# A change to a kernel

A Trainium2 kernel in raw Bass. Each change is traced through the code before it is run; then its result is given, and at the end why.

## The inputs

From the reference program:

~~~python
D_MODEL = 1024
BATCH = 1
SEQ = 256
DEPTH = 2
DEC_BATCH = 8
DEC_SEQ = 1
PAST_LEN = 2048
PAGE_SIZE = 128
N_EVEN = (DEPTH + 1) // 2
N_ODD = DEPTH // 2
SSD_HEAD_DIM = 64
SSD_HEADS = 16
D_SSD = SSD_HEADS * SSD_HEAD_DIM
SSD_GROUPS = 4
SSD_HEADS_PER_GROUP = SSD_HEADS // SSD_GROUPS
SSD_STATE = 128
SSD_CONV = 4
SSD_CHUNK = 128
SSD_CONV_DIM = D_SSD + 2 * SSD_GROUPS * SSD_STATE
DT_MIN = 0.001
DT_MAX = 0.1
GMLP_CHUNK = 128
GMLP_GROUPS = 8
D_GMLP = D_MODEL
GMLP_GROUP_DIM = D_GMLP // GMLP_GROUPS
IN_DIM = D_SSD + SSD_CONV_DIM + SSD_HEADS + 2 * D_GMLP
MIX_DIM = D_SSD + D_GMLP
D_CONF = D_MODEL
CONF_KERNEL = 31
D_FF = 2816
N_EXPERTS = 8
TOP_K = 2
RMS_EPS = 1e-6
LN_EPS = 1e-5
kernel_name = "hybrid_ssd_gmlp_conformer_moe_step"
~~~

The reference program's inputs, by name, type and shape:

~~~text
x_prompt: float32 [1, 256, 1024]
x_sample: float32 [8, 1, 1024]
state_ssm: float32 [1, 8, 16, 64, 128]
state_ssd_conv: float32 [1, 8, 3, 2048]
state_conf_conv: float32 [1, 8, 30, 1024]
norm_mix_even: float32 [1, 1024]
w_in_even: float32 [1, 1024, 5136]
ssd_conv_w: float32 [1, 4, 2048]
ssd_conv_b: float32 [1, 2048]
ssd_dt_bias: float32 [1, 16]
ssd_a_log: float32 [1, 16]
ssd_d: float32 [1, 16]
ssd_norm: float32 [1, 1024]
gmlp_ln_g: float32 [1, 1024]
gmlp_ln_b: float32 [1, 1024]
gmlp_w_s: float32 [1, 8, 128, 128]
gmlp_b_s: float32 [1, 8, 128]
w_out_even: float32 [1, 2048, 1024]
norm_ffn_even: float32 [1, 1024]
ffn_w_gate: float32 [1, 1024, 2816]
ffn_w_up: float32 [1, 1024, 2816]
ffn_w_down: float32 [1, 2816, 1024]
norm_mix_odd: float32 [1, 1024]
conf_w1: float32 [1, 1024, 2048]
conf_b1: float32 [1, 2048]
conf_dw_w: float32 [1, 31, 1024]
conf_dw_b: float32 [1, 1024]
conf_ln_g: float32 [1, 1024]
conf_ln_b: float32 [1, 1024]
conf_w2: float32 [1, 1024, 1024]
conf_b2: float32 [1, 1024]
norm_ffn_odd: float32 [1, 1024]
moe_router: float32 [1, 1024, 8]
moe_w_gate: float32 [1, 8, 1024, 2816]
moe_w_up: float32 [1, 8, 1024, 2816]
moe_w_down: float32 [1, 8, 2816, 1024]
final_norm: float32 [1024]
~~~

## The kernel

This version passes the check below. Parts that the changes do not touch are left out, as marked.

~~~python
from contextlib import ExitStack
import concourse.bass as bass
from concourse import mybir
F32 = mybir.dt.float32
I32 = mybir.dt.int32
ALU = mybir.AluOpType
ACT = mybir.ActivationFunctionType
AX = mybir.AxisListType
P = 128
D = 1024
DC = D // P
TP = 256
TS = 8
T = TP + TS
BLK = 3
# ... lines 16 to 18 left out
HD = 64
# ... lines 20 to 23 left out
EXP = 8
# ... lines 25 to 50 left out
    for r in range(2):
        for b0, b1 in SEGS:
            nb, q0 = b1 - b0, 0
            while q0 < P:
                j, at = divmod(P * b0 + nb * q0, CUT)
                q1 = min(P, q0 + (CUT - at) // nb)
                out.append((3 * r + j, 0, P, r, P * b0, nb, q0, q1, at))
                q0 = q1
    return out
EXITS = {cap: exits(cap) for cap in (64, 96, P)}
def turns(cap):
    if cap == 64:
        return [(UP_BANKS[64][k], k + 1, 0) for k in range(4)]
    if cap == 96:
        return [(6, 1, 0), (7, 3, 0)] + [(k, 4 + k, 0) for k in range(4)]
    return [(0, 2, 0), (1, 4, 0), (2, 6, 0), (6, 8, 0), (7, 10, 0), (3, 12, 0), (0, 6, 1), (1, 12, 2)]
TURNS = {cap: turns(cap) for cap in (64, 96, P)}
TURNS_FIRST = {64: 2, 96: 3, P: 6}
TURNS_OF_DOWN = {64: (1, 2, 3, 4), 96: (3, 4, 5, 6), P: (5, 5, 6, 8)}
def piece_table():
    cols = [2816] * DOWNS + [D * (b1 - b0) for b0, b1 in SEGS for _ in range(2)]
    placed, last, at = [], [], 0
    for n in cols * EXP:
        at = at if at + n <= RING_COLS else 0
        over = [m for m, (a, b) in enumerate(placed) if a < at + n and at < b]
        last.append(max(over + [len(placed) - RING_PIECES, -1]))
        placed.append((at, at + n))
        at += n
    item = range(PIECES * STATIC, PIECES * EXP)
    within = [max((m - item[0] for m in item if m < n and placed[m][0] < placed[n][1] and placed[n][0] < placed[m][1]),
# ... lines 81 to 87 stand in the diff
FPLAIN = 2
PAIRS = FC - FPLAIN
OUT_SUMS = (("s1", 0), "t1", ("s1", 1), ("s1", 2), ("s3", 0), "t3", ("s2", 0), "t2", "t4", ("s4", 0), ("c11", 0),
            ("c11", 1), ("c11", 2), ("s3", 1), ("s2", 1), ("s4", 1), ("s3", 2), ("s2", 2), ("s4", 2), ("s1", 3),
            ("s3", 3), ("s2", 3), ("s4", 3))
OUT_SUM = {name: n + 1 for n, name in enumerate(OUT_SUMS)}
FSUMS = len(OUT_SUMS)
KEPT = 5
FSIDE = 12
FH = FC // 2
TH = T // 2
KC = 31
PE_CHUNKS = (4, 5, 6, 7)
DVE_CHUNKS = (0, 1, 2, 3)
TAPS_BETWEEN = 15
MEANS_AFTER = ((), (0, 4), (1, 5), (6, 7, 2, 3))
TG = 8
CB = 32
REPL = TP + 4 * (TG - 1)
ITEMS = 1 + EXP * XROUNDS
LOADS = FF // 256
RMS_EPS = 1e-6
LN_EPS = 1e-5
NEG_BIG = -1e30
PARAMS = (("norm_mix_even", 8), ("ssd_conv_b", 16), ("ssd_norm", 8), ("gmlp_ln_g", 8), ("gmlp_ln_b", 8),
          ("norm_ffn_even", 8), ("norm_mix_odd", 8), ("conf_b1", 16), ("conf_dw_b", 8), ("conf_ln_g", 8),
          ("conf_ln_b", 8), ("conf_b2", 8), ("norm_ffn_odd", 8))
COL = {}
for _name, _n in PARAMS:
    COL[_name] = sum(n for _, n in PARAMS[:len(COL)])
# ... lines 118 to 229 left out
        item["gather"] = use(4, 5)
        out.append(item)
    return out
USES = bank_uses()
STEP4 = USES[EXP]["start"][0] - USES[EXP - 1]["start"][0]
STEP5 = USES[EXP]["start"][1] - USES[EXP - 1]["start"][1]
EXIT_BASE = [sum(len(EXITS[SEQ_CAP[k]]) for k in range(s)) for s in range(EXP)]
TURN_BASE = [sum(len(TURNS[SEQ_CAP[k]]) for k in range(s)) for s in range(EXP)]
FULL_BASE = [sum(FULLS[SEQ_CAP[k]] for k in range(s)) for s in range(EXP)]
XEXITS, XTURNS, XFULLS = len(EXITS[SEQ_CAP[STATIC]]), len(TURNS[SEQ_CAP[STATIC]]), FULLS[SEQ_CAP[STATIC]]
def build(nc, i, o):
    TILES = psum_tiles()
    NUM = {name: n for n, (name, _) in enumerate(TILES)}
    RING = 7
    ctx = ExitStack()
    with ctx:
        def sb(name, cols, dt=F32, parts=P):
            return ctx.enter_context(nc.sbuf_tensor(name, [parts, cols], dt))
        sems = {}
        def sem(name):
            if name not in sems:
                sems[name] = ctx.enter_context(nc.semaphore(name))
            return sems[name]
        for _, drained in TILES:
            for s, _ in drained:
                sem(s)
        both = sb("both", 32256 + 20800)
        big = both[:, 0:32256]
        ring = big[:, 0:24576]
        sBC = big[0:TS, 25600:26624]
        bstile = big[:, 26624:27648]
        XTt = big[:, 27648:29760]
        Ht = big[:, 29760:31872]
        upper = big[:, 31872:32000]
        supper = big[:, 32000:32128]
        negm = big[:, 32128:32256]
        XT = XTt[:, :].rearrange("p (c t) -> p c t", c=DC)
        H = Ht[:, :].rearrange("p (c t) -> p c t", c=DC)
        ident = sb("ident", P)
        ones = sb("ones", P)
        par = sb("par", 512)
        iota = sb("iota", P)
        iota64 = sb("iota64", P)
        rstd = sb("rstd", T)
        muS = sb("muS", T)
        eps = sb("eps", 3)
        row16 = sb("row16", 16, parts=1)
        region = both[:, 32256:32256 + 20800]
        def reg(at, n):
            return region[:, at:at + n]
        rawt = reg(0, XBC * (T + 3))
        raw = rawt.rearrange("p (c t) -> p c t", c=XBC)
        BCr = reg(0, 2048).rearrange("p (s n) -> p s n", s=2)
        t2 = reg(2048, 1024)
        t3 = reg(3072, 1024)
        xct = reg(4272, XBC * T)
        xc = xct.rearrange("p (c t) -> p c t", c=XBC)
        GV = reg(8496, DC * T).rearrange("p (c t) -> p c t", c=DC)
        SQ0 = GV
        dtp = GV[:, 0, :]
        st = reg(10608, 4096).rearrange("p (b c n) -> p b c n", b=4, c=DC)
        xtk = reg(10608, 3072).rearrange("p (k d) -> p k d", k=BLK)
        wsT = reg(14704, 1024)
        cbuf = reg(15728, 384).rearrange("p (c k) -> p c k", c=XBC)
        small = reg(16112, 464)
        dtx, dtm, dta, adt = (small[:, 48 * k:48 * k + 48] for k in range(4))
        ncs = small[:, 192:224]
        tot = small[:, 224:256]
        wend = small[:, 256:288]
# ... lines 299 to 333 left out
        BCS = [BCr[:, :, 0:512], BCr[:, :, 512:1024], scr(0, 1024).rearrange("p (s n) -> p s n", s=2),
               big[:, 24576:25600].rearrange("p (s n) -> p s n", s=2)]
# ... lines 336 to 339 left out
        HT = reg(0, FC * T).rearrange("p (f t) -> p f t", f=FC)
        FSUM = [at.rearrange("p (i c m) -> p i c m", i=4, c=DC // 2) for at in (reg(7920, 2048), Ht[:, 0:2048])]
        FX = reg(16160, 4 * (DC // 2) * TH).rearrange("p (i c t) -> p i c t", i=4, c=DC // 2)
        DSUM = [reg(at, FH * P).rearrange("p (c m) -> p c m", c=FH) for at in (18272, 7920, 12192, 16160)]
        DX = [ring[:, at:at + FH * TH].rearrange("p (c t) -> p c t", c=FH) for at in (4692, 0, 1452, 2904)]
        OX1, OX3, OX2, OX4 = [reg(at, DC * TH).rearrange("p (c t) -> p c t", c=DC) for at in (14704, 1024, 2080, 3136)]
        block8 = lambda at: reg(at, DC * P).rearrange("p (c m) -> p c m", c=DC)
        OS1 = [block8(at) for at in (8496, 9520, 0, 8496)]
        OS2 = OS1[:3] + [block8(9520)]
        OS3 = [block8(at) for at in (4272, 10608, 4272, 10608)]
        OS4 = [block8(at) for at in (11632, 12656, 11632, 12656)]
        KEEP = big[:, 26688:26688 + 7 * TH].rearrange("p (k t) -> p k t", k=7)
        FW = [big[:, 24576 + 1056 * n:24576 + 1056 * (n + 1)].rearrange("p (k t) -> p k t", k=8) for n in range(2)]
        NPE = len(PE_CHUNKS)
        tapw = reg(0, NPE * TG * P).rearrange("p (n g j m) -> p n g j m", n=NPE, g=TG, j=4)
        wperm = reg(20636, 4 * TG * NPE)
        mask32 = sdt[:, 256:256 + CB]
        SQ2 = reg(5808, DC * T).rearrange("p (c t) -> p c t", c=DC)
        Hn = SQ2
        CA0 = 7920
        ca = reg(CA0, DC * (T + 30)).rearrange("p (c t) -> p c t", c=DC)
        ccb = reg(CA0 + 2352, 1920)
        ccbv = ccb.rearrange("p (c b k) -> p c b k", c=DC, b=TS)
        ccr = reg(CA0 + 4272, 2048).rearrange("p (s d) -> p s d", s=2)
        ctmp = reg(CA0 + 6320, 1920)
        CC = reg(CA0 + 8240, DC * T).rearrange("p (c t) -> p c t", c=DC)
        crw = reg(CA0 + 10352, 1024)
        sgb = reg(CA0 + 11376, 2 * T).rearrange("p (s t) -> p s t", s=2)
        siluG = reg(CA0 + 11904, 2 * T).rearrange("p (s t) -> p s t", s=2)
        ctail = reg(CA0 + 12432, 64)
# ... lines 370 to 385 stand in the diff
        SelGT = reg(14912, BLK * P)
        rt = reg(15680, 1408)
        L = rt[:, 0:24]
        rank = rt[:, 24:48]
        m1 = rt[:, 48:72]
        m2 = rt[:, 72:96]
        mask = rt[:, 96:120]
        tmp24 = rt[:, 120:144]
        v12 = rt[:, 144:150]
        gt12 = rt[:, 150:162]
        rtok = rt[:, 162:165]
        cnt = rt[:, 165:173]
        nrf = rt[:, 173:179]
        cmp1 = rt[:, 192:384]
        cmp2 = rt[:, 384:576]
        ltm = reg(20544, 64)
        valid = reg(20608, 3)
        posm = rt[:, 640:664]
        gate = rt[:, 664:688]
        NT = EXP + EXP * XROUNDS + 2
        pos0 = rt[:, 1328:1331]
        ptab = rt[:, 700:700 + 3 * NT].rearrange("p (k n) -> p k n", k=BLK)
        gtab = rt[:, 830:830 + 3 * NT].rearrange("p (k n) -> p k n", k=BLK)
        ssum = rt[:, 960:966]
        shalf = rt[:, 966:969]
        eidx = reg(20612, 8)
        seqr = reg(20620, 8)
        capv = reg(20628, 8)
        key = rt[:, 988:996]
        rank8 = rt[:, 996:1004]
        ordf = rt[:, 1004:1012]
# ... lines 417 to 463 left out
        PIECE_SEMS = [(name, arrived.get(name, 0)) for name in SLOT_SEMS]
        def piece_cols(s, n):
            at = STARTS[PIECES * s + n]
            return both[:, at:at + COLS[n]]
# ... lines 468 to 483 left out
        def _(sp):
# ... lines 485 to 549 left out
                        sem("tables_loaded"), 16)
                    sp.dma_start(o["ssd_conv_sample"][0, :, 0:2, :], i["state_ssd_conv"][0, :, 1:3, :]).then_inc(
                        sem("y_stored"), 16)
                    sp.dma_start(o["conf_conv_sample"][0, :, 0:29, :], i["state_conf_conv"][0, :, 1:30, :]).then_inc(
                        sem("y_stored"), 16)
            sp.wait_ge(sem("conv_prep"), 2 + NPE)
            for n in range(NPE):
                sp.wait_ge(sem(f"copied{n % 2}"), BC_ALL[n % 2] + 16 * (n // 2 + 1))
                for d in range(4):
                    w = REPL - (d == 3)
                    sp.dma_start(rep[n][CB * d:CB * (d + 1), :, 0:w],
                                 spread[n][:, d:d + w].rearrange("(j q) t -> q j t", j=4)).then_inc(
                        sem(REP_SEMS[n][0]), 16)
            def weights_of(e):
                return tuple(i[f"moe_w_{name}"][0, e] for name in ("gate", "up", "down"))
            def load_piece(of, s, n):
                if n < DOWNS:
                    c = n % DC
                    dst = piece_cols(s, n)
                    src = of[n // DC][:, P * c:P * (c + 1), :].rearrange("a p n -> p (a n)")
                else:
                    (b0, b1), r = SEGS[(n - DOWNS) // 2], n % 2
                    dst = piece_cols(s, n).rearrange("p (b n) -> p b n", b=b1 - b0)
                    first = HALF * r + P * b0
                    src = of[2][:, first:first + P * (b1 - b0), :].rearrange("a (p b) n -> p (a b) n", p=P)
                sp.dma_start(dst, src).then_inc(sem(PIECE_SEMS[(PIECES * s + n) % RING_PIECES][0]), 32)
            def first_expert():
                of = weights_of(slice(FIRST_EXPERT, FIRST_EXPERT + 1))
                for n in EARLY:
                    if n in EARLY_WAIT:
# ... lines 580 to 589 stand in the diff
                        sp.wait_ge(sem("w_used"), LAST_OVER[n] + 1)
                    load_piece(of, 0, n)
            def expert(e, s):
                of = weights_of(bass.ds(e, 1))
                for n in range(PIECES):
                    sp.wait_ge(sem("w_used"), LAST_OVER[PIECES * s + n] + 1)
                    load_piece(of, s, n)
            def further_expert(e, seq):
                of = weights_of(bass.ds(e, 1))
                for n in range(PIECES):
                    sp.wait_ge(sem("w_used"), seq * PIECES + (LAST_WITHIN[n] + 1))
                    load_piece(of, STATIC, n)
            first_expert()
            sp.wait_ge(sem("ord_ready"), 1)
            def chosen(s):
                return sp.value_load(tint[0:1, s], min_val=0, max_val=EXP - 1)
            for s in range(1, EXP):
                expert(chosen(slice(s + 2, s + 3)), s)
            sp.wait_ge(sem("ord_ready"), 2)
            rounds = sp.value_load(tint[0:1, 1:2], min_val=1, max_val=XROUNDS + 1)
            with sp.If(rounds > 1):
                with sp.Fori(1, rounds) as r:
                    with sp.Fori(0, EXP) as s:
                        further_expert(chosen(bass.ds(s + 2, 1)), r * EXP + s)
            yp = o["y_prompt"][0].rearrange("(k p) d -> p k d", p=P)
            sp.wait_ge(sem("out_ready"), 1)
            sp.dma_start(yp[:, 0], yout[:, 0, :]).then_inc(sem("y_stored"), 16)
            sp.wait_ge(sem("out_ready"), 2)
            sp.dma_start(yp[:, 1], yout[:, 1, :]).then_inc(sem("y_stored"), 16)
            sp.wait_ge(sem("out_ready"), 3)
            sp.dma_start(o["y_sample"].rearrange("b s d -> (b s) d"), yout[0:TS, 2, :]).then_inc(sem("y_stored"), 16)
        @block.gpsimd
        def _(pool):
            g = nc.gpsimd
            order = [0]
            def then(ins):
                order[0] += 1
                ins.then_inc(sem("pool_step"), 1)
                pool.wait_ge(sem("pool_step"), order[0])
            then(g.memset(ident[:, :], 0.0))
            then(g.memset(wdt[:, DC * 16:DC * 16 + 16], 0.0))
            g.affine_select(out=ident[:, :], in_=ident[:, :], compare_op=ALU.not_equal, fill=1.0, base=0,
                            pattern=[[-1, P]], channel_multiplier=1).then_inc(sem("const_ready"), 1)
            g.memset(ones[:, :], 1.0).then_inc(sem("const_ready"), 1)
            then(g.memset(esel, 0.0))
            g.affine_select(out=esel.rearrange("h c (s m) -> h c s m", s=2),
                            in_=esel.rearrange("h c (s m) -> h c s m", s=2), compare_op=ALU.not_equal, fill=1.0,
                            base=0, pattern=[[-2, DC], [-1, 2], [0, HD]],
                            channel_multiplier=1).then_inc(sem("const_ready"), 1)
            then(g.memset(upper[:, :], 1.0))
            g.affine_select(out=upper[:, :], in_=upper[:, :], compare_op=ALU.is_ge, fill=0.0, base=0,
                            pattern=[[1, P]], channel_multiplier=-1).then_inc(sem("const_ready"), 1)
            then(g.memset(supper[:, :], 1.0))
            g.affine_select(out=supper[:, :], in_=supper[:, :], compare_op=ALU.is_gt, fill=0.0, base=0,
                            pattern=[[1, P]], channel_multiplier=-1).then_inc(sem("const_ready"), 1)
            then(g.memset(negm[:, :], 0.0))
            g.affine_select(out=negm[:, :], in_=negm[:, :], compare_op=ALU.is_ge, fill=NEG_BIG, base=0,
                            pattern=[[1, P]], channel_multiplier=-1).then_inc(sem("const_ready"), 1)
            g.iota(iota[:, :], pattern=[[1, P]], base=0, channel_multiplier=0,
                   allow_small_or_imprecise_dtypes=True).then_inc(sem("const_ready"), 1)
            g.iota(iota64[:, :], pattern=[[0, 2], [1, P // 2]], base=0, channel_multiplier=0,
                   allow_small_or_imprecise_dtypes=True).then_inc(sem("const_ready"), 1)
            pool.wait_ge(sem("ws_loaded"), 16)
            g.affine_select(out=wsn, in_=wsn, compare_op=ALU.is_ge, fill=0.0, base=0,
                            pattern=[[0, DC], [-1, P]], channel_multiplier=1).then_inc(sem("wsn_ready"), 1)
            sdram = i["state_ssm"][0].rearrange("b (c r) p n -> (r p) b c n", r=2)
            odram = o["ssm_sample"][0].rearrange("b (c r) p n -> (r p) b c n", r=2)
            def load_state(b):
                pool.dma_start(st[:, b % 4], sdram[:, b]).then_inc(sem(f"st_loaded{b % 4}"), 16)
            pool.wait_ge(sem("xT_ready"), 6)
            for n in range(3):
                pool.wait_ge(sem(f"w_small{n}"), 16)
            for b in range(4):
                load_state(b)
            pool.wait_ge(sem("dtrep_ready"), 1)
            drv = dtrep.rearrange("p (c k) -> p c k", c=DC)
            def decay(b):
                pool.wait_ge(sem(f"st_loaded{b % 4}"), 16 * (b // 4 + 1))
                s = st[:, b % 4]
                g.tensor_tensor(s, s, bc(drv[:, :, 8 + b], 2, [P, DC, NST]), ALU.mult).then_inc(sem("st_decayed"), 1)
            decay(0)
            decay(1)
            for b in range(TS):
                pool.wait_ge(sem("st_new"), b + 1)
                pool.dma_start(odram[:, b], st[:, b % 4]).then_inc(sem(f"st_stored{b % 4}"), 16)
                if 1 <= b <= 4:
                    pool.wait_ge(sem(f"st_stored{b - 1}"), 16)
                    pool.wait_ge(sem("sy_mul"), b)
                    load_state(b + 3)
                if b + 2 < TS:
                    decay(b + 2)
            pool.wait_ge(sem("ccb_ready"), 4)
            then(g.memset(ltm, 1.0))
            g.affine_select(out=ltm.rearrange("p (e j) -> p e j", e=EXP), in_=ltm.rearrange("p (e j) -> p e j", e=EXP),
                            compare_op=ALU.is_gt, fill=0.0, base=0, pattern=[[1, EXP], [-1, EXP]],
                            channel_multiplier=0).then_inc(sem("route_const"), 1)
            then(g.memset(valid, 1.0))
            g.affine_select(out=valid[:, 2:3], in_=valid[:, 2:3], compare_op=ALU.is_gt, fill=0.0, base=TS,
                            pattern=[[0, 1]], channel_multiplier=-1).then_inc(sem("route_const"), 1)
            g.iota(eidx, pattern=[[1, EXP]], base=0, channel_multiplier=0,
                   allow_small_or_imprecise_dtypes=True).then_inc(sem("route_const"), 1)
            g.iota(tokid, pattern=[[P, BLK]], base=0, channel_multiplier=1,
                   allow_small_or_imprecise_dtypes=True).then_inc(sem("route_const"), 1)
            for s in range(EXP):
                g.memset(seqr[:, s:s + 1], float(SEQ_RANK[s])).then_inc(sem("route_const"), 1)
                g.memset(capv[:, s:s + 1], float(SEQ_CAP[s])).then_inc(sem("route_const"), 1)
            g.iota(iota32, pattern=[[0, 4], [1, P // 4]], base=64, channel_multiplier=0,
                   allow_small_or_imprecise_dtypes=True).then_inc(sem("route_const"), 1)
            pool.wait_ge(sem("par_ready"), 2)
            wt = par[:, 256:256 + 240].rearrange("p (k c) -> p c k", c=DC)
            for c in range(DC):
                last = g.tensor_tensor(ctmp[:, 240 * c:240 * (c + 1)].rearrange("p (b k) -> p b k", b=TS), ccbv[:, c],
                                       bc(wt[:, c, :], 1, [P, TS, 30]), ALU.mult)
            last.then_inc(sem("conv_side"), 1)
            pool.wait_ge(sem("h_ready"), 4 * DC)
            pool.wait_ge(sem("conv_prep"), 2)
            wpv = wperm.rearrange("p (j g n) -> p n g j", j=4, g=TG)
            for n in range(NPE):
                g.tensor_tensor(tapw[:, n], bc(mask32, 1, [P, TG * 4, CB]).rearrange("p (g j) m -> p g j m", g=TG),
                                bc(wpv[:, n], 3, [P, TG, 4, CB]), ALU.mult).then_inc(sem("conv_side"), 1)
            pool.wait_ge(sem("res_ready"), 24)
            pool.dma_start(fgain[:, :], i["final_norm"].rearrange("(a n) -> a n", a=1).broadcast_to([P, D])).then_inc(
                sem("fgain_loaded"), 16)
            def fetch_rows(s, t):
                cap = SEQ_CAP[min(s + 1, EXP - 1)]
                pool.wait_ge(sem("rows_known"), t + (s + 1))
                if s:
                    pool.wait_ge(sem("t_full5"), t * STEP5 + (USES[s - 1]["gather"][1] + 1))
                pool.sem_inc(sem("fetch_turn"), 1)
# ... lines 719 to 722 left out
            pool.wait_ge(sem("hrows_stored"), 48)
# ... lines 724 to 736 left out
        def _(act):
# ... lines 738 to 742 left out
            def square(k, c, SQ):
# ... lines 744 to 747 left out
                a.activation(SQ[:, c, :], (accT if k == 3 else XT)[:, c, :], ACT.Square).then_inc(sem("sq_ready"), 1)
# ... lines 749 to 963 left out
            for m, k in enumerate(HTK):
# ... lines 965 to 968 left out
                a.activation(htok[0:n, k // 2, 512 * (k % 2):512 * (k % 2) + 512], tile(("ht", m))[0:n, :], ACT.Copy,
                             scale=rtok[0:n, k // 2:k // 2 + 1]).then_inc(sem("htok_ready"), 1)
            act.wait_ge(sem("htok_ready"), 6)
            for k in range(BLK):
                act.dma_start(hrows[P * k:P * k + ROWS[k], :], htok[0:ROWS[k], k, :]).then_inc(sem("hrows_stored"), 16)
            def moe_xg(cap, n4):
                act.wait_ge(sem("t_full4"), n4 + 1)
                a.activation(xg[:, 0:4, 0:cap], psum[4][:, 0:4 * cap].rearrange("p (c j) -> p c j", c=4),
                             ACT.Copy).then_inc(sem("t_free4"), 1)
            def moe_item(s, t):
                cap = SEQ_CAP[s]
                used = PIECES * s + t * PIECES
                def silu(bank, p0, p1, r, a0, nb, q0, q1, at):
                    if bank == FULLS[cap]:
                        act.wait_ge(sem("w_used"), used + UPS)
                    else:
                        act.wait_ge(sem("gate_full"), t * XFULLS + (FULL_BASE[s] + bank + 1))
                    a.activation(act_view(p0, p1, r, a0, nb, q0, q1), exit_view(GATE_BANKS[cap][bank], p0, p1, nb, q0, q1, at),
                                 ACT.Silu).then_inc(sem("moe_silu"), 1)
                def columns(n):
                    bank = TURNS[cap][n][0]
                    act.wait_ge(sem("t_act"), t * XTURNS + (TURN_BASE[s] + n + 1))
                    if cap == P:
                        k, r = (n % 3, n // 3) if n < 6 else (3, n - 6)
                        b0, b1 = SEGS[k]
                        ins = a.activation(hT128[:, b0:b1, r, :], psum[bank][:, 0:WIDE[k]].rearrange(
                            "p (b j) -> p b j", b=b1 - b0), ACT.Copy)
                    elif cap == 96 and n < 2:
                        w = (384, 320)[n]
                        ins = a.activation(hTt[:, HALF + 384 * n:HALF + 384 * n + w], psum[bank][:, 0:w], ACT.Copy)
                    else:
                        b0, b1 = SEGS[n - 2 if cap == 96 else n]
                        ins = a.activation(hTt[:, P * b0:P * b1], psum[bank][:, 0:P * (b1 - b0)], ACT.Copy)
                    ins.then_inc(sem("ht_ready"), 1)
                for part in EXITS[cap]:
                    silu(*part)
                for n in range(TURNS_FIRST[cap]):
                    columns(n)
                moe_xg(SEQ_CAP[min(s + 1, EXP - 1)], t * STEP4 + USES[s]["gather"][0])
                for n in range(TURNS_FIRST[cap], len(TURNS[cap])):
                    columns(n)
                act.wait_ge(sem("w_used"), used + PIECES)
                n = 64 if cap == 64 else P
                a.activation(ysb[0:n, 0:512], psum[6][0:n, :], ACT.Copy).then_inc(sem("ysb_lo"), 1)
            moe_xg(SEQ_CAP[0], 0)
            act.wait_ge(sem("gate_diff"), 1)
            a.activation(gt12[:, 0:3], v12[:, 0:3], ACT.Exp).then_inc(sem("gate_exp"), 1)
            for s in range(STATIC):
                moe_item(s, 0)
            act.wait_ge(sem("ord_ready"), 2)
            items = act.value_load(tint[0:1, 0:1], min_val=1, max_val=ITEMS)
            with act.Fori(0, items) as t:
                moe_item(STATIC, t)
            load_root_table()
            for k in range(BLK):
                n = ROWS[k]
                for h in range(2):
                    act.wait_ge(sem("psum_full"), len(TILES) + 2 * k + h + 1)
                    a.activation(fsq[0:n, 512 * h:512 * (h + 1)], psum[LAST_BANK[k][h]][0:n, :], ACT.Square,
                                 accum_out=ssum[0:n, 2 * k + h:2 * k + h + 1]).then_inc(sem("fin_sq"), 1)
                act.wait_ge(sem("fin_sq"), 2 * k + 2)
                act.wait_ge(sem("fin_half"), k + 1)
                a.activation(ssum[0:n, 2 * k:2 * k + 1], ssum[0:n, 2 * k + 1:2 * k + 2], ACT.Sqrt, scale=1.0 / D,
                             bias=shalf[0:n, k:k + 1]).then_inc(sem("fin_root"), 1)
        @block.vector
        def _(dve):
            v = nc.vector
            order = [0]
            def then(ins):
                order[0] += 1
                ins.then_inc(sem("dve_step"), 1)
                dve.wait_ge(sem("dve_step"), order[0])
# ... lines 1041 to 1073 left out
            dve.wait_ge(sem("const_ready"), 1)
            then(v.tensor_reduce(mask32, ident[:, :].rearrange("p (d m) -> p m d", d=4), AX.X, ALU.add))
            dve.wait_ge(sem("const_ready"), 3)
# ... lines 1077 to 1355 left out
            def residual(k, name, bias=None, gain=None):
                for c in range(DC):
# ... lines 1358 to 1367 left out
                    sums = accT if k == 2 else XT
# ... lines 1369 to 1560 left out
                    v.tensor_tensor(sgb[:, 0, :], tile(("cg", 0))[:, 0:T], rstd[:, :], ALU.mult).then_inc(
                        sem("fg_scaled"), 1)
                dve.wait_ge(sem("sg_ready"), c + 1)
                v.scalar_tensor_tensor(out=ca[:, c, 30:30 + T], in0=value, scalar=col("conf_b1", c),
                                       in1=sgb[:, c % 2, :], op0=ALU.add, op1=ALU.mult).then_inc(sem("ca_ready"), 1)
                if c == 0:
                    dve.wait_ge(sem("conv_side"), 1)
                    ctl = ctail.rearrange("p (c b) -> p c b", c=DC)
                    then(v.tensor_reduce(ctail, ctmp.rearrange("p (m k) -> p m k", k=30), AX.X, ALU.add))
                    bd = COL["conf_dw_b"]
                    then(v.tensor_tensor(ctl, ctl, bc(par[:, bd:bd + 8], 2, [P, DC, TS]), ALU.add))
                dve.wait_ge(sem("ca_ready"), c + 1)
                v.scalar_tensor_tensor(out=CC[:, c, TP:T], in0=ca[:, c, 30 + TP:30 + T],
                                       scalar=col("conf_dw_w", 240 + c), in1=ctl[:, c], op0=ALU.mult,
                                       op1=ALU.add).then_inc(sem("cc_samples"), 1)
                if c in DVE_CHUNKS:
                    waiting.append(c)
                if c < DC - 1:
                    taps(TAPS_BETWEEN)
            taps(KC * len(DVE_CHUNKS))
            dve.wait_ge(sem("cc_samples"), DC)
            dve.wait_ge(sem("cc_conv"), len(DVE_CHUNKS))
            dve.wait_ge(sem("cc_taps"), len(PE_CHUNKS))
            layer_norm_mean("lnc_mean", CC, "cc_cent")
            dve.wait_ge(sem("cc_cent"), DC)
            layer_norm_rstd("lnc_var")
            for c in range(DC):
                v.tensor_tensor(CC[:, c, :], CC[:, c, :], rstd[:, :], ALU.mult).then_inc(sem("cc_norm"), 1)
            v.memset(htok[:, 2, :], 0.0).then_inc(sem("moe_zero"), 1)
            after(v.memset(rtok, 0.0))
            v.memset(L, 0.0).then_inc(sem("moe_zero"), 1)
            residual(2, "w2", "conf_b2", "norm_ffn_odd")
            reach()
            dve.wait_ge(sem("route_const"), 5 + 2 * EXP)
            dve.wait_ge(sem("moe_zero"), 2)
            filled(dve, "lg")
            v.tensor_copy(L[:, 0:16], tile("lg")[:, 0:16]).then_inc(sem("routed"), 1)
            v.tensor_copy(L[0:TS, 16:24], tile("lg")[0:TS, 16:24]).then_inc(sem("routed"), 1)
            dve.wait_ge(sem("routed"), 2)
            c1 = cmp1.rearrange("p (k e j) -> p k e j", k=BLK, e=EXP)
            c2 = cmp2.rearrange("p (k e j) -> p k e j", k=BLK, e=EXP)
            Lv = L.rearrange("p (k e) -> p k e", k=BLK)
            lj = bc(Lv, 2, [P, BLK, EXP, EXP])
            le = bc(Lv, 3, [P, BLK, EXP, EXP])
            then(v.tensor_tensor(c2, lj, le, ALU.is_equal))
            after(v.tensor_tensor(c1, lj, le, ALU.is_gt))
            then(v.tensor_tensor(c2, c2, bc(ltm.rearrange("p (e j) -> p e j", e=EXP), 1, [P, BLK, EXP, EXP]), ALU.mult))
            then(v.tensor_tensor(cmp1, cmp1, cmp2, ALU.add))
            then(v.tensor_reduce(rank, cmp1.rearrange("p (m j) -> p m j", j=EXP), AX.X, ALU.add))
            k8 = lambda ap: ap.rearrange("p (k e) -> p k e", k=BLK)
            vb = bc(valid, 2, [P, BLK, EXP])
            v.scalar_tensor_tensor(out=k8(mask), in0=k8(rank), scalar=1.5, in1=vb, op0=ALU.is_lt, op1=ALU.mult).then_inc(
                sem("mask_ready"), 1)
            filled(dve, "rtok")
            v.reciprocal(rtok[:, 0:2], tile("rtok")[:, 0:2]).then_inc(sem("routed"), 1)
            v.reciprocal(rtok[0:TS, 2:3], tile("rtok")[0:TS, 2:3]).then_inc(sem("routed"), 1)
            after(v.scalar_tensor_tensor(out=k8(m1), in0=k8(rank), scalar=0.0, in1=vb, op0=ALU.is_equal, op1=ALU.mult))
            after(v.scalar_tensor_tensor(out=k8(m2), in0=k8(rank), scalar=1.0, in1=vb, op0=ALU.is_equal, op1=ALU.mult))
            filled(dve, "pos")
            dve.wait_ge(sem("mask_ready"), 1)
            k8a = lambda ap: bc(ap, 1, [P, EXP, EXP])
            k8b = lambda ap: bc(ap, 2, [P, EXP, EXP])
            ej = lambda ap: ap.rearrange("p (e j) -> p e j", e=EXP)
            v.scalar_tensor_tensor(out=posm, in0=tile("pos")[:, 0:24], scalar=1000.0, in1=mask, op0=ALU.add,
                                   op1=ALU.mult).then_inc(sem("pos_ready"), 1)
            dve.wait_ge(sem("pos_ready"), 1)
            v.tensor_copy(cnt, tile("pos")[:, 24:32]).then_inc(sem("pos_ready"), 1)
# ... lines 1628 to 1636 left out
            then(v.tensor_tensor(ej(pt1[:, 0:64]), k8a(key), k8b(key), ALU.is_gt))
# ... lines 1638 to 1649 left out
            def moe_xg(cap, n5):
                dve.wait_ge(sem("t_full5"), n5 + 1)
# ... lines 1652 to 1666 left out
            for r in range(XROUNDS):
                after(v.tensor_scalar(nrf[:, 1 + r:2 + r], nrf[:, 0:1], float(SEQ_CAP[EXP - 1] * r), None,
                                      ALU.is_gt))
# ... lines 1670 to 1695 left out
            def gates_turned(n4, n5=None, rows=None):
                dve.wait_ge(sem("t_full4"), n4 + 1)
# ... lines 1698 to 1700 left out
                if n5 is not None:
                    dve.wait_ge(sem("t_full5"), n5 + 1)
                    v.tensor_copy(SelXT[:, :], psum[5][:, 0:BLK * P]).then_inc(sem("t_free5"), 1)
            def scattered(n4, n5):
                for b in range(SCAT):
                    lo, hi = accT[:, b, :], accT[:, SCAT + b, :]
                    dve.wait_ge(sem("t_full4"), n4 + (b + 1))
                    v.tensor_tensor(lo, lo, psum[4][:, 0:T], ALU.add).then_inc(sem("t_free4"), 1)
                    dve.wait_ge(sem("t_full5"), n5 + (b + 1))
                    v.tensor_tensor(hi, hi, psum[5][:, 0:T], ALU.add).then_inc(sem("t_free5"), 1)
            def moe_item(s, t):
# ... lines 1712 to 1725 left out
                else:
                    dve.wait_ge(sem("t_full4"), USES[s]["selT"][0] + 1)
# ... lines 1728 to 1748 left out
                if cap != 64:
                    ins = v.tensor_copy(ysb[:, 512:1024], psum[7][:, :])
                else:
                    ins = v.tensor_copy(ysb[64:128, 0:512], psum[6][64:128, :])
# ... lines 1753 to 1756 left out
            dve.wait_ge(sem("t_full4"), 1)
# ... lines 1758 to 1779 left out
        def _(pe):
# ... lines 1781 to 1830 left out
            pe.wait_ge(sem("const_ready"), 1)
# ... lines 1832 to 1845 left out
            pe.wait_ge(sem("const_ready"), 2)
            for c in range(DC):
                stat("norm0", "sq_ready", 0, SQ0, c)
            pe.wait_ge(sem("const_ready"), 3)
# ... lines 1850 to 1892 left out
                    if s + j != 1 or s:
                        continue
                    pe.wait_ge(sem("xc_ready"), XBC + 1)
                    for k in range(2):
                        ps = claim(("sBC", k))
                        for g in range(GR):
                            ins = tr(ps[0:TS, P * g:P * (g + 1)], xc[:, 8 + 4 * k + g, TP:T], ident[:, :])
                        done(ins)
                    pe.wait_ge(sem("dt_act"), 5)
                    ps = claim("dtT")
                    tr(ps[0:HEADS, 0:8], dta[0:TS, 32:48], ident[0:TS, 0:TS])
                    done(tr(ps[0:HEADS, 8:16], dtx[0:TS, 16:32], ident[0:TS, 0:TS]))
                    pe.wait_ge(sem("dtT_ready"), 1)
                    ps = claim("dtrep")
                    done(mm(ps[:, 0:P], odd, scr(10368, P)[0:HEADS, :], start=True, stop=True))
            for s in range(2):
                w = weights(("in", 3088 + 512 * s)).rearrange("p (c n) -> p c n", c=DC)
                for j in range(4):
                    project(("u", 4 * s + j), w, P * j, DC, H)
                    if s == 0 and j == 1:
                        stat_part("lnv_mean_part", "gv_ready", GV)
                    if s == 0 and j == 2:
                        stat_joined("lnv_mean", SQ1[:, 0, :])
                    if s == 1 and j == 0:
                        stat_part("lnv_var_part", "vsq_ready", SQ1)
                        for k in range(4):
                            q, half = k // 2, k % 2
                            ps = claim(("xtok", k))
                            for i in range(4):
                                ins = tr(ps[:, P * i:P * (i + 1)], xc[:, 4 * half + i, P * q:P * (q + 1)], ident[:, :])
                            done(ins)
                        stat_joined("lnv_var", SQ1[:, 0, :])
            pe.wait_ge(sem("adt_ready"), 1)
            pe.wait_ge(sem("const_ready"), 8)
            ps = claim("cs")
            mm(ps[:, 0:32], upper[:, :], adt[:, 0:32], start=True, stop=True)
            done(mm(ps[:, 32:64], ones[:, :], adt[:, 0:32], start=True, stop=True))
            pe.wait_ge(sem("xc_ready"), XBC + 1)
            for q in range(2):
                ps = claim(("Btok", q))
                for g in range(GR):
                    ins = tr(ps[:, P * g:P * (g + 1)], xc[:, 8 + g, P * q:P * (q + 1)], ident[:, :])
                done(ins)
            for k in range(2):
                ps = claim(("vrow", k))
                for j in range(4):
                    pe.wait_ge(sem("vn_ready"), 4 * k + j + 1)
                    ins = tr(ps[0:TS, P * j:P * (j + 1)], GV[:, 4 * k + j, TP:T], ident[:, :])
                done(ins)
            for k in range(4):
                q, half = k // 2, k % 2
                ps = claim(("vtok", k))
                for j in range(4):
                    ins = tr(ps[:, P * j:P * (j + 1)], GV[:, 4 * half + j, P * q:P * (q + 1)], ident[:, :])
                done(ins)
            pe.wait_ge(sem("xw_ready"), 1)
            pe.wait_ge(sem("btok_ready"), 2)
            for k in range(2):
                ps = claim(("prevT", k))
                for j in range(2):
                    g = 2 * k + j
                    ins = mm(ps[:, 256 * j:256 * (j + 1)], Btok[:, 0, P * g:P * (g + 1)], xw0[:, 256 * g:256 * (g + 1)],
                             start=True, stop=True)
                done(ins)
            pe.wait_ge(sem("wsT_ready"), 2)
            pe.wait_ge(sem("vtok_ready"), 4)
            for g in range(DC):
# ... lines 1960 to 2220 left out
            keep_busy(1, accT[:, 0, :])
# ... lines 2222 to 2225 left out
            for k in range(BLK):
                mm(ps[:, 8 * k:8 * k + 8], supper[:, :], mask[:, 8 * k:8 * k + 8], start=True, stop=k == 0)
# ... lines 2228 to 2233 left out
            keep_busy(3, accT[:, 0, :])
            def gather(cap, value, n4, n5, halves=(0, 1)):
                pe.wait_ge(sem("sel_ready"), value)
                for half in halves:
# ... lines 2238 to 2240 left out
                    for c in range(4):
                        d = 4 * half + c
                        for b in range(BLK):
                            ins = mm(psum[4 + half][:, cap * c:cap * (c + 1)], htok[:, b, P * d:P * (d + 1)],
# ... lines 2245 to 2258 left out
            def turn_gates(value, n4, n5=None, rows=None):
# ... lines 2260 to 2270 left out
                ins.then_inc(sem("t_full4"), 1)
                if n5 is not None:
# ... lines 2273 to 2275 left out
                    ins.then_inc(sem("t_full5"), 1)
            def scatter(cap, value, selT, n4, n5, blocks):
# ... lines 2278 to 2281 left out
                for b in blocks:
                    at = slice(P * b, P * b + P)
                    if cap == 96:
                        pe.wait_ge(sem("t_free4"), n4 + b)
                        pe.wait_ge(sem("t_free5"), n5 + b)
                        for m, turned in enumerate((SelGT, SelXT)):
                            for h in range(2):
                                rows = slice(64 * h, 64 * h + 64)
                                ins = mm(psum[4 + h][:, 0:T], ysb[rows, 512 * m + P * b:512 * m + P * b + P],
# ... lines 2291 to 2294 left out
                    for h, n in enumerate((n4, n5)):
                        pe.wait_ge(sem(f"t_free{4 + h}"), n + b)
                        if cap == P:
                            ins = mm(psum[4 + h][:, 0:T], ysb[:, 512 * h + P * b:512 * h + P * b + P], SelGT[:, 0:T],
                                     start=True, stop=True)
                        else:
                            ins = mm(psum[4 + h][:, 0:T], ysb[64 * h:64 * h + 64, at], SelGT[64 * h:64 * h + 64, 0:T],
                                     start=True, stop=True)
                        ins.then_inc(sem(f"t_full{4 + h}"), 1)
            def sum_rows(k, h):
                n = ROWS[k]
                for j in range(4):
                    mm(psum[LAST_BANK[k][h]][0:n, P * j:P * (j + 1)], accT[:, 4 * h + j, P * k:P * k + n], ident[:, :],
# ... lines 2308 to 2311 left out
            def moe_item(s, t):
                cap = SEQ_CAP[s]
                def piece(n):
                    at = (PIECES * s + n) % RING_PIECES
                    loads = len(range((at - PIECES * s) % RING_PIECES, PIECES, RING_PIECES))
                    name, base = PIECE_SEMS[at]
                    pe.wait_ge(sem(name), t * (32 * loads) + (base + 32 * ((PIECES * s + n) // RING_PIECES + 1)))
# ... lines 2319 to 2474 left out
            for k in range(BLK):
                n = ROWS[k]
                for h in range(2):
                    mm(psum[LAST_BANK[k][h]][0:n, :], SelGT[64 * h:64 * h + 64, P * k:P * k + n],
                       ysb[64 * h:64 * h + 64, 0:512], start=False, stop=True).then_inc(sem("psum_full"), 1)
# ... lines 2480 to 2505 left out
~~~

## The check

Each version is built for the chip and then run in the instruction-level simulator with its race detector on. The run must end, and the outputs must be finite and agree with the reference within bounds. A version can fail by a data race, a semaphore race, a deadlock, NaN or inf, wrong values, a read of memory that it has not written, or a refusal by the build. The simulator fills memory that was never written with NaN and refuses most reads of bytes that still belong to an earlier tile. The race detector takes semaphore waits and drains, with what follows from them, as order. Queue order serves between TensorE's matmuls and transposes, except in the row-tile case below; on another engine it does not order a compute instruction's write after an earlier compute instruction's read, whatever the distance. It also counts as data races, when nothing orders them, two engines on one PSUM bank and 32-partition quadrant, reads included; two matmuls from different row tiles of one tiling mode into one bank and quadrant; and two Pool instructions in which different Q7 cores both read or both write the same 16 partitions, the cores being counted from each operand's start partition. A wait on an engine's compute instruction covers its earlier compute instructions. Most reads of SBUF or PSUM bytes last written under another tensor's name are refused, padding included.

## Change 1, to the kernel above

~~~diff
--- before.py
+++ after.py
@@ -81,7 +81,7 @@
                   default=-1) for n in item]
     return cols, [a for a, _ in placed], last, within
 COLS, STARTS, LAST_OVER, LAST_WITHIN = piece_table()
-EARLY = (0, 2, 1, 3, 8, 4, 5, 6, 7, 9, 10, 11)
+EARLY = (0, 2, 1, 3, 8, 12, 4, 5, 6, 7, 9, 10, 11)
 EARLY_WAIT = {0: ("cg", 7), 1: ("taps", 4), 3: ("taps", 5), 8: ("taps", 7), 4: ("w2", 3), 6: ("w2", 7), 10: ("ht", 5)}
 SLOT_SEMS = ("w_slot0", "mw1", "w_slot1", "w_small0", "w_slot2", "w_small1", "mw6", "w_slot3", "mw8", "w_small2", "mw10",
              "mw11", "mw12")
@@ -370,16 +370,16 @@
         rep = [ring[:, 6144 * n + 4096:6144 * n + 4096 + 4 * REPL] for n in range(4)] + [reg(CA0 + 4272, 4 * REPL)]
         rep = [r.rearrange("p (j t) -> p j t", j=4) for r in rep]
         spread = [nc.dram_tensor(f"spread{n}", [P, REPL + 3], F32).ap() for n in range(NPE)]
-        htok = reg(0, 3072).rearrange("p (k d) -> p k d", k=BLK)
+        htok = reg(7168, 3072).rearrange("p (k d) -> p k d", k=BLK)
         act_sb = reg(4352, 2 * HALF).rearrange("p (r q) -> p r q", r=2)
         fsq = reg(4352, 1024)
         hTt = reg(7168, 2816)
         hT128 = hTt.rearrange("p (b r j) -> p b r j", r=2, j=P)
         hT64 = hTt[:, 0:1408].rearrange("p (b r j) -> p b r j", r=2, j=64)
         hT32 = hTt[:, HALF:HALF + 2 * WIDE[0]].rearrange("p (y b h r j) -> p y b h r j", y=2, h=2, r=2, j=32)
-        accT = reg(9984, DC * T).rearrange("p (c t) -> p c t", c=DC)
+        accT = reg(11008, DC * T).rearrange("p (c t) -> p c t", c=DC)
         yout = both[:, 0:BLK * D].rearrange("p (k d) -> p k d", k=BLK)
-        ysb = reg(12096, 1024)
+        ysb = reg(9984, 1024)
         xg = reg(13120, 1024).rearrange("p (c j) -> p c j", c=DC)
         Sel = reg(14144, BLK * P).rearrange("p (k j) -> p k j", k=BLK)
         SelG = reg(14528, BLK * P).rearrange("p (k j) -> p k j", k=BLK)
@@ -580,10 +580,6 @@
                         filled(sp, EARLY_WAIT[n])
                     if n == 9:
                         sp.wait_ge(sem("res_ready"), 24)
-                    if n == 11:
-                        sp.wait_ge(sem("t_full4"), 1)
-                        sp.wait_ge(sem("t_full5"), 1)
-                        sp.wait_ge(sem("hrows_stored"), 48)
                     load_piece(of, 0, n)
                 for n in range(len(EARLY), PIECES):
                     if LAST_OVER[n] >= 0:
~~~

### Trace

1. Hunks in order.
 - `EARLY` gains 12 after 8. This touches ring piece 12 and its semaphore slot, `mw12`.
 - `htok` moves from reg 0..3072 to 7168..10240.
 - `accT` moves from 9984..12096 to 11008..13120.
 - `ysb` moves from 12096..13120 to 9984..11008.
 - `first_expert` loses three SP waits before piece 11: `t_full4` 1, `t_full5` 1 and `hrows_stored` 48.

2. Does the `EARLY` list still cover each piece once? It holds 0 to 12, thirteen entries, and the following loop starts at `len(EARLY)` = 13. The slot list also has thirteen names, so piece 12 increments its own `mw12`. The PE waits by slot name, so issuing 12 before 4 changes no count. No cycle follows from this.

3. Where does piece 12 land? Pieces before `DOWNS` are 2816 columns wide. Piece 11 covers 30976..33792 of `both`, and piece 12 covers 33792..36608. The region starts at 32256, so they take reg 0..1536 and 1536..4352. `act_sb` starts at 4352, so they stop short of it. The new `htok` is clear of both, which makes the removed waits unnecessary for the piece loads.

4. Does piece 12 overwrite live taps weights? `tapw` is reg 0..4096 (4·8·128), read by PE. Piece 8 first executes `filled(sp, ("taps", 7))`, and piece 12 follows it on SP. PE matmuls complete in program order, so the tap reads up to that tile are over. No later printed user of reg 1536..4352 other than the old `htok` appears. This closes as far as the printed lines go.

5. Do the moved tiles collide with each other? `ysb` ends at 11008, `accT` runs to 13120 and `xg` begins at 13120. `hTt` is 7168..9984, exactly below `ysb`. These long-lived tiles are disjoint. The new `htok` overlaps all of `hTt`, plus `ysb` columns 9984..10240.

6. Early writes onto the new places. `ca` is 7920..10272, and `v.memset(htok[:, 2, :], 0.0)` now writes 9216..10240, chunks 4 to 7 of `ca`. DVE has waited for `cc_samples` 8, `cc_conv` 4 and `cc_taps` 4. The taps path passes through `copied`, the SP replication and PE, so those reads are ordered. Any reads of `ca` for the convolution-state outputs are in left-out lines, so that remains unseen. `accT` now lies over `ccb` and `ccr` (10272..14240). The printed `ccb` reader signals `conv_side`, which DVE waits for. The PE reader of `ccr` is left out.

7. Who reads `htok` last? PE reads it in `gather` for the first item. ACT issues three stores: `act.dma_start(hrows[...], htok[...]).then_inc(sem("hrows_stored"), 16)`, total 48. The PE reads precede later PE turns in queue order, and ACT also waits `t_full4` in `moe_xg(SEQ_CAP[0], 0)`. The gather is therefore ordered before the `hTt` writes.

8. Are the DMA reads ordered before the `hTt` writes? In `moe_item(0, 0)` ACT runs the `silu` exits, then `columns(0)`. That waits `t_act` at 1 and writes into `hTt`, inside 7168..9984 for every capacity. ACT issuing the DMAs earlier proves nothing, since issue is not completion. The Trainium skill (DMA: Bandwidth & Descriptors) makes only the completion semaphore's full count the sign that a DMA is finished. `t_act` comes from PE after the product of gates and ups.

9. Can 48 reach ACT by another path? Formerly SP waited for 48 before piece 11, which the up projection needs, so the PE wait on `mw11` carried it into `t_act`. That wait is removed. The remaining printed wait is `pool.wait_ge(sem("hrows_stored"), 48)`, ahead of the row fetches. Fetch 0 serves item 1's gather. ACT handles that in the `moe_xg` placed after the first `TURNS_FIRST` columns (2, 3 or 6), so item 1's gather need not precede `columns(0)`. The left-out PE and DVE item lines could carry a wait, but no printed line does.

10. Middle and last trips: item 1 and later rest on fetched rows, so Pool's wait has then passed. Item 7 writes `hTt` long after the stores. The exposure is item 0 only. Its `ysb` write at 9984..10240 comes after item 1's `moe_xg` on ACT and is probably covered.

11. Weighing: semaphore counts hold and the piece placement is clean. The foremost fault is the unordered pair in item 0, the `hrows` stores reading `htok` against ACT's copy into `hTt`. A race detector would report it whatever the timing. The forecast is a data race, with the remaining doubt in hidden item lines.

Verdict before the run: it fails with a data race (chance of passing: 27 in 100).

### Result

The version failed with a data race.

~~~text
RaceCondition: Single-core race (core 0)
WRITE(both) without proper synchronization with prior op READ(both) which is PE instruction #2196, but this WRITE is only synchronized with PE instructions through #2192. The current op is SDMA packets on HWDGE queue of SP (qSPDynamicHW) engines 0,1,2,3,4,5,6,7,8,9,10,11,12,13,14,15 (#106 on engine 0).
Prior Instruction I-7288 :  PE Matmult out=[dt.float32@ps5_set+16:[[512, 128], [1, 8]]] in=[dt.float32@both_set+48048:[[53056, 128], [1, 8]], dt.float32@both_set+32000:[[53056, 128], [1, 128]]] start_tensor_calc=True stop_tensor_calc=False tile_size=(128, 128) tile_position=(0, 0) 
Current Instruction I-208 :  SP DMACopy out=[dt.float32@both_set+30976:[[53056, 128], [1, 2816]]] in=[dt.float32@in_moe_w_up_dram_set+1081344:[[2816, 128], [1, 2816]]] queue=qSPDynamicHW mode=Copy oob_is_err=True cce_op=AluOpType.bypass single_packet=False ant_dge_precooked=True  update:S[mw11]+=32
~~~

## Trying a fix

SP instruction I-208 loads piece 11 into columns 30976..33792 of `both` while PE I-7288 reads `supper` from column 32000 against `mask` at 48048: the `pos` product for k = 2. SP is ordered through PE #2192; the read is #2196. Step 3 checked only the region part of piece 11. The deleted waits on `t_full4` and `t_full5` had placed the load after the gather, hence after `pos`. Piece 11 needs an order after tile `pos`; an `EARLY_WAIT` entry supplies it without waiting for `htok` reads. The deleted `hrows_stored` wait leaves steps 8 and 9's second fault: the stores read `htok` at reg 7168..10240, and `columns` in item 0 overwrites it. ACT must see 48 there.

~~~diff
--- before.py
+++ after.py
@@ -83,5 +83,6 @@
 COLS, STARTS, LAST_OVER, LAST_WITHIN = piece_table()
 EARLY = (0, 2, 1, 3, 8, 12, 4, 5, 6, 7, 9, 10, 11)
-EARLY_WAIT = {0: ("cg", 7), 1: ("taps", 4), 3: ("taps", 5), 8: ("taps", 7), 4: ("w2", 3), 6: ("w2", 7), 10: ("ht", 5)}
+EARLY_WAIT = {0: ("cg", 7), 1: ("taps", 4), 3: ("taps", 5), 8: ("taps", 7), 4: ("w2", 3), 6: ("w2", 7), 10: ("ht", 5),
+              11: "pos"}
 SLOT_SEMS = ("w_slot0", "mw1", "w_slot1", "w_small0", "w_slot2", "w_small1", "mw6", "w_slot3", "mw8", "w_small2", "mw10",
              "mw11", "mw12")
@@ -999,4 +1000,6 @@
                 for part in EXITS[cap]:
                     silu(*part)
+                if s == 0:
+                    act.wait_ge(sem("hrows_stored"), 48)
                 for n in range(TURNS_FIRST[cap]):
                     columns(n)
~~~

Completion of `pos` covers all three `supper` products, so the load of piece 11 follows them. The ACT wait follows its own stores and precedes the first `hTt` write, and neither wait depends on piece 11, so no cycle appears. The remaining risk is a reader of columns 30976..32256 after `pos` in left-out lines, a hidden use of `EARLY_WAIT`, or another collision of the moved tiles. These doubts weigh less than the printed order. Chance of passing: 77 in 100.

The patched version passed the check.

The run confirms that the two hunks together pass; neither was tested alone, and the patched version was not run on a chip. The `pos` entry cures the reported fault by ordering the load after the last `supper` product. It gives up only the part of the earlier load that would overlap `pos`, not the freedom from the gather and the stores. The ACT wait gives up `columns(0)` before the stores finish. The printed lines show no further place to mend.

## Why change 1 failed

The deciding rule comes from the check: a DMA's write needs an order after a compute instruction's earlier read of the same bytes, through semaphore waits or drains and what follows from them. Before the change, the SP waits for `t_full4` 1 and `t_full5` 1 gave it, because PE issues the first gather after the `pos` matmuls. The Trainium skill (Trainium Architecture — The Big Picture) calls unsynced concurrent access to the same memory a real hazard, so a chip could count positions with weight data; this was not run.

For the `hrows` stores the rule is the one of step 8: bytes that a DMA reads may be overwritten once its full count has been waited for. Before the change `htok` lay at reg 0..3072, clear of `hTt`, and SP's wait for 48 guarded it against piece 11.

The trace in hindsight. The forecast was right, but by a wrong cause: step 11 named the `hrows` stores against the `hTt` copy, while the run reported piece 11 over `supper`.

Step 3 is false where it says the new `htok` being clear "makes the removed waits unnecessary for the piece loads": those waits also kept the load behind the reads of `supper`. Step 11 is false where it says "the piece placement is clean", for the same reason.

Steps 8 and 9 describe a second fault, likely real: no printed wait orders the stores before `columns(0)`, though item lines are left out. The runs do not settle it, because the first stopped at piece 11 and the patched version carries the added ACT wait for 48. Steps 4, 6 and 10 also leaned on left-out lines.

To carry over. When waits before a DMA load are removed because one buffer has moved, list every other tensor in the destination range, constants included, and check that each one's last reader is still ordered before the load.
